# A change to a kernel

A Trainium2 kernel in raw Bass. Each change is traced through the code before it is run; then its result is given, and at the end why.

## The inputs

From the reference program:

~~~python
D_MODEL = 2048
BATCH = 1
SEQ = 256
DEPTH = 2
CHUNK = 64
N_MIXERS = 2
N_LAYERS_A = (DEPTH + 1) // 2
N_LAYERS_B = DEPTH // 2
FOX_HEADS = 16
FOX_HEAD_DIM = D_MODEL // FOX_HEADS
FOX_QKV = FOX_HEADS * FOX_HEAD_DIM
FOX_IN = 3 * FOX_QKV + FOX_HEADS
FOX_Q_BLOCK = 128
FOX_FORGET_BIAS = 3.0
SWA_Q_HEADS = 32
SWA_KV_HEADS = 4
SWA_HEAD_DIM = D_MODEL // SWA_Q_HEADS
SWA_Q = SWA_Q_HEADS * SWA_HEAD_DIM
SWA_KV = SWA_KV_HEADS * SWA_HEAD_DIM
SWA_IN = SWA_Q + 2 * SWA_KV
SWA_WINDOW = 128
SWA_WIN_CHUNKS = SWA_WINDOW // CHUNK
ROPE_THETA = 10000.0
D_FF = 11 * D_MODEL // 4
CONV_WIDTH = 3
EPS = 1e-6
kernel_name = "fox_swa_sink_convglu_hybrid"
_drawn_inputs = setup_inputs
def setup_inputs(seed: int = 0) -> dict:
    key = jax.random.key(seed)
    ks = jax.random.split(key, 17)
    def normal(k, shape, scale):
        return jax.random.normal(k, shape, jnp.float32) * scale
    out_scale = (2 * DEPTH) ** -0.5
    return {
        "x": normal(ks[0], (BATCH, SEQ, D_MODEL), 1.0),
        "attn_norm": 1.0 + normal(ks[1], (DEPTH, D_MODEL), 0.1),
        "ffn_norm": 1.0 + normal(ks[2], (DEPTH, D_MODEL), 0.1),
        "fox_w_in": normal(ks[3], (N_LAYERS_A, D_MODEL, FOX_IN), D_MODEL ** -0.5),
        "fox_f_bias": FOX_FORGET_BIAS + normal(ks[4], (N_LAYERS_A, FOX_HEADS), 0.5),
        "fox_q_norm": 1.0 + normal(ks[5], (N_LAYERS_A, FOX_HEAD_DIM), 0.1),
        "fox_k_norm": 1.0 + normal(ks[6], (N_LAYERS_A, FOX_HEAD_DIM), 0.1),
        "fox_w_out": normal(ks[7], (N_LAYERS_A, FOX_QKV, D_MODEL), FOX_QKV ** -0.5 * out_scale),
        "swa_w_in": normal(ks[8], (N_LAYERS_B, D_MODEL, SWA_IN), D_MODEL ** -0.5),
        "swa_q_norm": 1.0 + normal(ks[9], (N_LAYERS_B, SWA_HEAD_DIM), 0.1),
        "swa_k_norm": 1.0 + normal(ks[10], (N_LAYERS_B, SWA_HEAD_DIM), 0.1),
        "swa_sinks": normal(ks[11], (N_LAYERS_B, SWA_Q_HEADS), 0.5),
        "swa_w_out": normal(ks[12], (N_LAYERS_B, SWA_Q, D_MODEL), SWA_Q ** -0.5 * out_scale),
        "ffn_w_up": normal(ks[13], (DEPTH, D_MODEL, 2 * D_FF), D_MODEL ** -0.5),
        "ffn_conv_w": normal(ks[14], (DEPTH, CONV_WIDTH, D_FF), CONV_WIDTH ** -0.5),
        "ffn_conv_b": normal(ks[15], (DEPTH, D_FF), 0.02),
        "ffn_w_down": normal(ks[16], (DEPTH, D_FF, D_MODEL), D_FF ** -0.5 * out_scale),
    }
def setup_inputs(seed=0):
    import zlib
    import numpy as np
    out = dict(_drawn_inputs(seed))
    spreads = {}
    factors = {'fox_q_norm': 3.259,
     'fox_k_norm': 3.726,
     'swa_q_norm': 7.133,
     'swa_k_norm': 7.045,
     'swa_sinks': 8.0,
     'ffn_conv_b': 6.973}
    for name, (base, spread) in spreads.items():
        noise = np.random.default_rng([zlib.crc32(name.encode()), seed]).standard_normal(out[name].shape)
        drawn = base * np.exp(spread * noise) if base else spread * noise
        out[name] = __import__('jax').numpy.asarray(drawn.astype(out[name].dtype))
    for name, factor in factors.items():
        out[name] = (out[name] * factor).astype(out[name].dtype)
    return out
~~~

## The kernel

This version passes the check below. Parts that the changes do not touch are left out, as marked.

~~~python
from contextlib import ExitStack
import numpy as np
import concourse.bass as bass
from concourse import mybir
F32 = mybir.dt.float32
F32R = mybir.dt.float32r
ACT = mybir.ActivationFunctionType
ALU = mybir.AluOpType
AX_X = mybir.AxisListType.X
P = 128
D = 2048
T = 256
TT = T // P
KT = D // P
FF = 11 * D // 4
FT = FF // P
LAYERS = 2
EPS = 1e-6
FOX_H, FOX_D = 16, 128
FOX_GROUPS = FOX_H // 4
SWA_H, SWA_KV, SWA_D = 32, 4, 64
SWA_GROUPS = SWA_H // 4
CHUNK = 64
NEG = -1e30
WARM = 11
FILL = 4
RAW = 4
UNIT = 1024
GROUP4 = 8
DOWN_UNITS = FT // 2
UP_GROUPS = FF // 512
OUT_UNITS = KT * D // UNIT
U_FOX = 0
F_AT = 8
U_FOX_OUT = U_FOX + 24 * FOX_GROUPS + 2
U_FFN = [U_FOX_OUT + OUT_UNITS, 0]
U_SWA = U_FFN[0] + 2 * GROUP4 * UP_GROUPS + 4 * DOWN_UNITS
SWA_CHUNKS = 5
U_SWA_OUT = U_SWA + 8 * SWA_CHUNKS
U_FFN[1] = U_SWA_OUT + OUT_UNITS
U_END = U_FFN[1] + 2 * GROUP4 * UP_GROUPS + 4 * DOWN_UNITS
def constant_table():
    i = np.arange(P)
    parts = {}
    parts["ident"] = np.eye(P)
    parts["causal"] = np.where(i[:, None] >= i[None, :], 0.0, NEG)
    half = SWA_D // 2
    j = np.arange(SWA_D)
    inv = np.float32(10000.0) ** (-np.arange(half, dtype=np.float32) / np.float32(half))
    ang = np.arange(T, dtype=np.float32)[:, None] * inv.astype(np.float32)[j % half][None, :]
    tokens = lambda a: a.reshape(TT, P, SWA_D).transpose(1, 0, 2).reshape(P, TT * SWA_D)
    parts["cos"] = tokens(np.cos(ang))
    parts["sin"] = tokens(np.sin(ang) * np.where(j < half, -1.0, 1.0)[None, :])
    at, cols = {}, 0
    for name, a in parts.items():
        at[name] = (cols, cols + a.shape[1])
        cols += a.shape[1]
    return np.concatenate([a.astype(np.float32) for a in parts.values()], axis=1), at
def trunk(nc, x, attn_norm, ffn_norm, fox_w_in, fox_f_bias, fox_q_norm, fox_k_norm, fox_w_out,
          swa_w_in, swa_q_norm, swa_k_norm, swa_sinks, swa_w_out, ffn_w_up, ffn_conv_w,
          ffn_conv_b, ffn_w_down, out):
    table, col = constant_table()
    consts = nc.inline_tensor(table, name="const_table").ap()
    c_rows = nc.dram_tensor("c_rows", (FOX_H, T), F32, kind="Internal").ap()
    with ExitStack() as ctx:
        def sem(name):
            return ctx.enter_context(nc.semaphore(name))
        place = [nc.sbuf_base + (-nc.sbuf_base) % 512]
        def sb(name, shape, dt=F32, at=None):
            size = int(np.prod(shape[1:])) * 4
            size += -size % 32
            if at is None:
                at = place[0]
                place[0] += size
            assert at + size <= nc.sbuf_usable_end, (name, at + size)
            return nc.alloc_sbuf_tensor_at(name, shape, dt, offset=at)
        xk = sb("xk", [P, TT, D])
        hs = sb("hs", [P, KT, 2, T], F32R)
        raw = [sb(f"raw{s}", [P, UNIT]) for s in range(RAW)]
        whi = [sb(f"whi{s}", [P, UNIT], F32R) for s in range(RAW)]
        wlo = [sb(f"wlo{s}", [P, UNIT], F32R) for s in range(RAW)]
        ident = sb("ident", [P, P])
        gains = sb("gains", [P, 2 * LAYERS, KT])
        conv = sb("conv", [P, LAYERS, 4, FT])
        eps = sb("eps", [P, 1])
        rln = sb("rln", [P, T])
        rbc = sb("rbc", [P, T])
        rcol = sb("rcol", [P, TT])
        rlc = sb("rlc", [P, TT])
        ssp = sb("ssp", [P, TT, 4])
        ssum = sb("ssum", [P, TT])
        sqj = sb("sqj", [P, TT, 512])
        hf_at = place[0]
        hf = sb("hf", [P, 4, T])
        gbuf = sb("gbuf", [P, 4, T + 2])
        ybuf_at = place[0]
        ybuf = sb("ybuf", [P, 4, T])
        place[0] += -place[0] % 512
        region = place[0]
        gs = sb("gs", [P, UP_GROUPS, 4, 2, T], F32R, at=region)
        inr = [region]
        place[0] = region + FT * 2 * T * 4
        def rg(name, shape, dt=F32):
            size = int(np.prod(shape[1:])) * 4
            size += -size % 32
            inr[0] += size
            assert inr[0] <= region + FT * 2 * T * 4
            return sb(name, shape, dt, at=inr[0] - size)
# ... lines 109 to 161 left out
        ps = ctx.enter_context(nc.psum_tensor("ps", [P, 8, 512], F32))
        w_land = [sem(f"w_land{s}") for s in range(RAW)]
# ... lines 164 to 169 left out
        hi_ready = sem("hi_ready")
        lo_ready = sem("lo_ready")
        unit_done = sem("unit_done")
# ... lines 173 to 251 left out
        v_up = sem("v_up")
        v_gu = sem("v_gu")
        a_gh = sem("a_gh")
        v_glo = sem("v_glo")
        p_half = sem("p_half")
        v_out = sem("v_out")
        def rows(w, k0, kk, c0, cc):
            return w[k0 * P:(k0 + kk) * P, c0:c0 + cc].rearrange("(k p) c -> p k c", p=P)
        fox_in, swa_in = fox_w_in[0], swa_w_in[0]
        fox_cols = [0, D, 2 * D]
        F0 = 3 * D + FOX_H - P
        OUT_EARLY = 4
        SWA_OUT_EARLY = 12
        FOX_ORDER = [(g, j) for g in range(4) for j in range(8)]
        SWA_ORDER = [(g, j) for js in ((0, 1, 2, 3, 4), (5,), (6, 7)) for g in (0, 1) for j in js] + FOX_ORDER[16:]
        def fox_unit(i):
            return U_FOX + (i if i < F_AT else i + 2)
        def x_after(n, g):
            return 4 * (n - 1) + g + 1
# ... lines 271 to 335 left out
        def border_steps(units, n, last):
            steps, waiting = [], None
            for u, kind, g, j in units:
                if j == last:
                    steps.append(("res", n, g, u))
                steps.append(("unit", u, kind, g, j))
                if n <= 3 and waiting is not None:
                    steps += [("xt", n, waiting), ("prep", n, waiting)]
                    waiting = None
                if n <= 3 and j == last:
                    steps.append(("ss", n, g))
                    waiting = g
            return steps
        def out_plan(base, first, n):
            order = FOX_ORDER if n == 1 else SWA_ORDER
            return border_steps([(base + i, "o") + order[i] for i in range(first, OUT_UNITS)], n, 7)
        def down_plan(layer):
            base = U_FFN[layer] + 16 * UP_GROUPS
            return border_steps([(base + i, "d", i // DOWN_UNITS, i % DOWN_UNITS) for i in range(4 * DOWN_UNITS)],
                                2 * layer + 2, DOWN_UNITS - 1)
        def head_bank(h):
            return 4 + h % 2
        def key_start(c):
            return (0, 0, CHUNK, 2 * CHUNK)[c]
        def stats_bank(n):
            return 5 if n == 0 else 7
        def stats_no(n):
            return (1, 2, 0, 3)[n]
        def group_bank(kind, g):
            if kind in "QKV":
                return 2 * ((3 * g + "QKV".index(kind)) % 2)
            if kind == "s":
                return (2, 0, 2, 6)[g]
            return 6 if kind == "o" and g == 3 else 2 * (g % 2)
        def swa_tile(c):
            return 4 if c == 0 else 8
        def xt_banks(n, g):
            return (4, 6, 2, 4)[g] if n == 0 else 4
        def proj_banks(u):
            return 6
        def q_chunks(m):
            return qc[:, m % 2, :, :, :]
        def out_half(m, h):
            return oT[:, 2 * m:2 * m + 2, h, :].rearrange("p f (c t) -> p f c t", c=4)
        def out_acc(m):
            return ps[:, 7, :].rearrange("p (c f t) -> p f c t", c=4, f=2)
        GAIN = (0, 2, 1, 3)
        block = ctx.enter_context(nc.Block())
        @block.sync
        def _(sp):
            def load(u, src, slot):
                n = src.shape[1]
                if not isinstance(u, int) or u >= RAW:
                    sp.wait_ge(lo_ready, u - RAW + 1)
                sp.dma_start(raw[slot][:, :].rearrange("p (k c) -> p k c", k=n), src)\
                    .then_inc(w_land[slot], 16)
            def fox_load(p, i):
                u = fox_unit(24 * p + i)
                load(u, rows(fox_in, 2 * (i % 8), 2, fox_cols[i // 8] + 512 * p, 512), u % RAW)
# ... lines 395 to 425 left out
            def ffn_loads(layer):
                base = U_FFN[layer]
                with sp.Fori(0, UP_GROUPS) as i:
                    for j in range(16):
                        w = ffn_w_up[layer].rearrange("(k p) (h g c) -> p k h g c", p=P, h=2, c=512)
                        k0 = 2 * (j % 8)
                        load(base + 16 * i + j, w[:, k0:k0 + 2, j // 8, i, :], (base + j) % RAW)
                base += 16 * UP_GROUPS
                with sp.Fori(0, 2) as i:
                    for j in range(2 * DOWN_UNITS):
                        w = ffn_w_down[layer].rearrange("(k p) (i g c) -> p k i g c", p=P, i=2, c=512)
                        k0 = 2 * (j % DOWN_UNITS)
                        load(base + 2 * DOWN_UNITS * i + j, w[:, k0:k0 + 2, i, j // DOWN_UNITS, :],
                             (base + j) % RAW)
            ffn_loads(0)
            sp.wait_ge(unit_done, U_SWA - 8)
            sp.dma_start(swa_tab[:, :, :, :].rearrange("p a t d -> p (a t d)"), consts[:, col["cos"][0]:col["sin"][1]]).then_inc(s_land, 16)
            for n in range(8 * SWA_CHUNKS):
                c0 = 512 * (n // 8 - 1) if n >= 8 else D
                load(U_SWA + n, rows(swa_in, 2 * (n % 8), 2, c0, 512), (U_SWA + n) % RAW)
# ... lines 446 to 448 left out
            for q in range(4):
                if q < 3:
                    sp.wait_ge(v_x, x_after(4, q))
                for t in range(TT):
# ... lines 453 to 455 left out
                    sp.dma_start(out[0, t * P:(t + 1) * P, c], xk[:, t, c]).then_inc(o_land, 16)
            sp.wait_ge(o_land, 8 * 16)
        @block.scalar
        def _(act):
            cs = lambda name: consts[:, col[name][0]:col[name][1]]
            act.preload_act_table_set("natural_log_exp_and_others")
            act.dma_start(ident[:, :], cs("ident")).then_inc(i_land, 16)
            act.dma_start(grow[:, 0:2, :], attn_norm.rearrange("l (k p) -> k l p", p=P)).then_inc(g_land, 16)
            def conv_hi(u, slot):
                act.wait_ge(w_land[slot], 16 * (u // RAW + 1))
                if u >= RAW:
                    act.wait_ge(unit_done, u - RAW + 1)
                act.activation(whi[slot][:, :], raw[slot][:, :], ACT.Copy).then_inc(hi_ready, 1)
            def conv_hi_loop(layer, first, step, i, j):
                u0 = first + j
                act.wait_ge(w_land[u0 % RAW], (step // RAW * 16) * i + 16 * (u0 // RAW + 1))
                act.wait_ge(up_hi, step * i + (step * UP_GROUPS * layer + j + 1))
                act.activation(whi[u0 % RAW][:, :], raw[u0 % RAW][:, :], ACT.Copy).then_inc(hi_ready, 1)
            def square_x(n, g):
                c = slice(512 * g, 512 * g + 512)
# ... lines 476 to 486 left out
            def prep(n, g, part=range(4)):
                for q in part:
                    k = 4 * g + q
                    if q % 2 == 0:
                        act.wait_ge(p_xt, 8 * n + k // 2 + 1)
                    act.activation(hs[:, k, 0, :], ps[:, xt_banks(n, g) + q // 2, T * (q % 2):T * (q % 2) + T], ACT.Copy,
                                   scale=gains[:, GAIN[n], k:k + 1]).then_inc(a_hh, 1)
            def stats(n):
                b = stats_bank(n)
                act.wait_ge(p_ss, stats_no(n))
                act.activation(rln[:, :], ps[:, b, 0:T], ACT.Ln, bias=eps[:, 0:1], scale=1.0 / D).then_inc(a_rln, 1)
                act.wait_ge(a_rln, stats_no(n))
                act.activation(rbc[:, :], rln[:, :], ACT.Exp, scale=-0.5).then_inc(a_r, 1)
            def step(s):
# ... lines 501 to 504 left out
                elif kind == "ss":
                    square_x(n, s[2])
                elif kind == "prep":
                    prep(n, s[2])
                elif kind == "stats":
                    stats(n)
                elif kind == "rcol":
                    act.wait_ge(v_ss, n + 1)
                    act.activation(rlc[:, :], ssum[:, :], ACT.Ln, bias=eps[:, 0:1], scale=1.0 / D).then_inc(a_rlc, 1)
                    act.wait_ge(a_rlc, n // 2 + 1)
                    act.activation(rcol[:, :], rlc[:, :], ACT.Exp, scale=-0.5).then_inc(a_rc, 1)
                elif kind == "f1":
                    act.wait_ge(unit_done, U_FOX + F_AT + 2)
                    act.wait_ge(f_land, 4 * 16)
                    act.activation(fe[96:128, :], ps[0:32, 6, 0:T], ACT.Copy)
                    act.activation(fz[96:128, :], ps[96:128, 6, 0:T], ACT.Copy).then_inc(a_fz, 1)
                elif kind == "f2":
                    act.wait_ge(v_f, 7)
# ... lines 523 to 653 left out
            def ffn(layer):
                base, it0 = U_FFN[layer], UP_GROUPS * layer
                def up_group(i, first):
                    for j in range(16):
                        conv_hi_loop(layer, base + RAW, 16, i, j)
                        if first and j == 0:
                            prep(2 * layer + 1, 3)
                        if first and j == 3:
                            stats(2 * layer + 1)
                            act.preload_act_table_set("silu_and_others")
                        if j == 7:
                            act.wait_ge(unit_done, 16 * i + (base + 8))
                            act.wait_ge(v_tap, 3 * i + (3 * it0 + 1))
                            act.activation(gbuf[:, :, 2:T + 2], ps[:, 0:4, 0:T], ACT.Copy).then_inc(a_g, 1)
                        if j == 11:
                            act.wait_ge(v_tap, 3 * i + (3 * it0 + 4))
                            act.activation(ybuf[:, :, :], ybuf[:, :, :], ACT.Silu).then_inc(a_silu, 1)
                        if j == 15:
                            act.wait_ge(unit_done, 16 * i + (base + 16))
                            act.wait_ge(v_glo, i + (it0 + 1))
                            act.activation(hf[:, :, :], ps[:, 4:8, 0:T], ACT.Copy).then_inc(a_u, 1)
                            act.wait_ge(v_gu, i + (it0 + 1))
                            act.activation(gs[:, i, :, 0, :], hf[:, :, :], ACT.Copy).then_inc(a_gh, 1)
                up_group(0, True)
                with act.Fori(1, UP_GROUPS) as i:
                    up_group(i, False)
                act.preload_act_table_set("natural_log_exp_and_others")
                for s in down_plan(layer):
                    step(s)
# ... lines 683 to 700 left out
        def _(pool):
            pool.wait_ge(unit_done, U_SWA)
            pool.memset(prs[:, :, 0:2, CHUNK:P], 0.0).then_inc(g_zero, 1)
        @block.vector
        def _(dve):
            tt = dve.tensor_tensor
            def conv_lo(u):
                slot = u % RAW
                dve.wait_ge(hi_ready, u + 1)
                if U_FOX + F_AT <= u < U_FOX + F_AT + 2:
                    cols = lambda buf, c: buf[slot][:, :].rearrange("p (k c) -> p k c", c=P)[:, :, c:c + FOX_H]
                    tt(cols(whi, FOX_H), cols(raw, P - FOX_H), cols(whi, P - FOX_H).bitcast(F32), ALU.subtract).then_inc(lo_ready, 1)
                    return
                tt(wlo[slot][:, :], raw[slot][:, :], whi[slot][:, :].bitcast(F32), ALU.subtract).then_inc(lo_ready, 1)
            def conv_lo_loop(first, step_, i, j):
                u0 = first + j
                slot = u0 % RAW
                dve.wait_ge(hi_ready, step_ * i + (u0 + 1))
                dve.wait_ge(unit_done, step_ * i + (u0 - RAW + 1))
                tt(wlo[slot][:, :], raw[slot][:, :], whi[slot][:, :].bitcast(F32), ALU.subtract).then_inc(lo_ready, 1)
            def residual(n, g, u):
                b = group_bank(("o", "d", "s", "d")[n - 1], g)
                c = slice(512 * g, 512 * g + 512)
                if n == 4 and g == 3:
                    for t in range(TT):
                        dve.wait_ge(p_half if t == 0 else unit_done, 1 if t == 0 else u + 1)
                        tt(xk[:, t, c], xk[:, t, c], ps[:, b + t, :], ALU.add).then_inc(v_out, 1)
                else:
                    dve.wait_ge(unit_done, u + 1)
                    tt(xk[:, :, c], xk[:, :, c], ps[:, b:b + 2, :], ALU.add).then_inc(v_x, 1)
            def prep(n, g, part=range(4)):
                for q in part:
                    k = 4 * g + q
                    if q % 2 == 0:
                        dve.wait_ge(a_hh, KT * n + k + 2)
                    dve.scalar_tensor_tensor(hs[:, k, 1, :], ps[:, xt_banks(n, g) + q // 2, T * (q % 2):T * (q % 2) + T],
                                             gains[:, GAIN[n], k:k + 1], hs[:, k, 0, :].bitcast(F32),
                                             ALU.mult, ALU.subtract).then_inc(v_hl, 1)
            def step(s):
                kind, n = s[0], s[1]
                if kind == "unit":
                    if n + RAW < U_END:
                        conv_lo(n + RAW)
                elif kind == "res":
                    residual(n, s[2], s[3])
                elif kind == "prep":
                    prep(n, s[2])
                elif kind == "tab":
                    dve.wait_ge(p_tab, 2)
                    dve.tensor_copy(gains[:, 2:4, :], ps[:, 6, 8 * FT:8 * FT + 2 * KT].rearrange("p (n k) -> p n k", k=KT))
                    dve.tensor_copy(conv[:, :, :, :], ps[:, 6, 0:8 * FT].rearrange("p (l w f) -> p l w f", l=LAYERS, w=4)).then_inc(v_tab, 1)
                elif kind == "sum":
                    dve.wait_ge(a_ss, 4 * n + 4)
# ... lines 754 to 904 left out
            def ffn(layer):
                base, it0 = U_FFN[layer], UP_GROUPS * layer
                rms4 = rbc[:, None, :].to_broadcast([P, 4, T])
                def up_group(i, first):
                    for j in range(16):
                        conv_lo_loop(base + RAW, 16, i, j)
                        if first and j == 0:
                            prep(2 * layer + 1, 3)
                        if first and j == 1:
                            step(("sum", 2 * layer + 1))
                        if j == 7:
                            dve.wait_ge(a_g, i + (it0 + 1))
                            tt(gbuf[:, :, 2:T + 2], gbuf[:, :, 2:T + 2], ps[:, 0:4, T:2 * T], ALU.add).then_inc(v_gate, 1)
                            dve.wait_ge(v_gate, i + (it0 + 2))
                            dve.wait_ge(a_r, stats_no(2 * layer + 1))
                            tt(gbuf[:, :, 2:T + 2], gbuf[:, :, 2:T + 2], rms4, ALU.mult).then_inc(v_gr, 1)
                            dve.wait_ge(v_gr, i + (it0 + 1))
                            taps = conv[:, layer, :, :].rearrange("p w (i f) -> p w i f", f=4)
                        if 7 <= j < 10:
                            w = j - 7
                            if w:
                                dve.wait_ge(v_tap, 3 * i + (3 * it0 + w + 1))
                            for f in range(4):
                                c = lambda m: taps[:, m, i, f:f + 1]
                                if w == 0:
                                    last = dve.tensor_scalar(ybuf[:, f, :], gbuf[:, f, 0:T], c(0), c(3), ALU.mult, ALU.add)
                                else:
                                    last = dve.scalar_tensor_tensor(ybuf[:, f, :], gbuf[:, f, w:w + T], c(w),
                                                                    ybuf[:, f, :], ALU.mult, ALU.add)
                            last.then_inc(v_tap, 1)
                        if j == 13:
                            dve.wait_ge(a_silu, i + (it0 + 1))
                            tt(ybuf[:, :, :], ybuf[:, :, :], rms4, ALU.mult).then_inc(v_yr, 1)
                        if j == 15:
                            dve.wait_ge(a_u, i + (it0 + 1))
                            tt(hf[:, :, :], hf[:, :, :], ps[:, 4:8, T:2 * T], ALU.add).then_inc(v_up, 1)
                            dve.wait_ge(v_up, i + (it0 + 2))
                            dve.wait_ge(v_yr, i + (it0 + 1))
                            tt(hf[:, :, :], hf[:, :, :], ybuf[:, :, :], ALU.mult).then_inc(v_gu, 1)
                            dve.wait_ge(a_gh, i + (it0 + 1))
                            tt(gs[:, i, :, 1, :], hf[:, :, :], gs[:, i, :, 0, :].bitcast(F32), ALU.subtract).then_inc(v_glo, 1)
                up_group(0, True)
                with dve.Fori(1, UP_GROUPS) as i:
                    up_group(i, False)
                for s in down_plan(layer):
                    step(s)
            dve.memset(ones_t[:, :], 1.0).then_inc(v_set, 1)
            for free in (v_gate, v_up, v_tap, v_glo):
                dve.sem_inc(free, 1)
            dve.memset(eps[:, :], EPS).then_inc(v_set, 1)
            dve.memset(gbuf[:, :, 0:2], 0.0).then_inc(v_set, 1)
            dve.memset(fb[96:128, :], 0.0).then_inc(v_set, 1)
            dve.wait_ge(v_set, 4)
# ... lines 958 to 974 left out
        def _(pe):
            def mm_hi(slot, kj, f, width, moving, bank, first, last=False):
                c = (kj * width + f) * P
                return pe.matmul(ps[:, bank, :], whi[slot][:, c:c + P], moving.rearrange("p h t -> p (h t)"),
                                 start=first, stop=last)
            def mm_lo(slot, kj, f, width, moving, bank, last):
                c = (kj * width + f) * P
                return pe.matmul(ps[:, bank, 0:T], wlo[slot][:, c:c + P], moving[:, 0, :], start=False, stop=last)
            def mm_x(slot, w, kj, src, h, t, bank, first, last):
                return pe.matmul(ps[:, bank + t, :], src[:, h, t * P:(t + 1) * P], w[slot][:, 512 * kj:512 * kj + 512],
                                 start=first, stop=last)
            def token_unit(s):
                _, u, kind, g, j = s
                slot, b, ends = u % RAW, group_bank("s" if kind == "o" and u >= U_SWA else kind, g), FT if kind == "d" else KT
                src = lambda k: {"o": oT, "d": gs}.get(kind, hs)[:, k, :, :] if kind != "d" else gs[:, k // 4, k % 4, :, :]
                if j == 0:
                    free_group(s)
                for k in (2 * j, 2 * j + 1):
                    if kind == "o" and u < U_FFN[0]:
                        if g == 0:
                            pe.wait_ge(v_ol, k + 1)
                    elif kind == "o":
                        if g < 2:
                            pe.wait_ge(s_ol, k // 2 + 1)
                    elif kind == "W" and g == 0:
                        pe.wait_ge(v_hl, 2 * KT + k + 1)
                    elif kind == "Q" and g == 0:
                        pe.wait_ge(v_hl, k + 1)
                    elif kind == "d" and g == 0:
                        pe.wait_ge(v_glo, UP_GROUPS * (0 if u < U_SWA else 1) + k // 4 + 2)
                if u == U_END - 1:
                    pe.wait_ge(lo_ready, u + 1)
                    for t in range(TT):
                        for kj in range(2):
                            k = 2 * j + kj
                            mm_x(slot, whi, kj, src(k), 0, t, b, False, False)
                            mm_x(slot, whi, kj, src(k), 1, t, b, False, False)
                            last = mm_x(slot, wlo, kj, src(k), 0, t, b, False, kj == 1)
                        last.then_inc(unit_done if t else p_half, 1)
                    return
                pe.wait_ge(hi_ready, u + 1)
                for kj in range(2):
                    k = 2 * j + kj
                    for t in range(TT):
                        mm_x(slot, whi, kj, src(k), 0, t, b, k == 0, False)
                        mm_x(slot, whi, kj, src(k), 1, t, b, False, False)
                pe.wait_ge(lo_ready, u + 1)
                for kj in range(2):
                    k = 2 * j + kj
                    for t in range(TT):
                        last = mm_x(slot, wlo, kj, src(k), 0, t, b, False, k == ends - 1)
                last.then_inc(unit_done, 1)
            def free_group(s):
                _, u, kind, g, j = s
                n = 1 if u < U_FFN[0] else 2 if u < U_SWA else 3 if u < U_FFN[1] else 4
                if kind in "QKV":
                    c = 3 * g + "QKV".index(kind) - 2
                    if c >= 0 and c % 3 == 2:
                        pe.wait_ge(f_v, c // 3 + 1)
                    elif c >= 0:
                        pe.wait_ge(f_qn, 2 * (c // 3) + c % 3 + 1)
                    return
                if kind == "W":
                    pe.wait_ge(*((v_x, x_after(2, 2)), (v_x, x_after(2, 3)), (a_kz, 1), (w_qe, 2), (w_qe, 4))[g])
                    if g == 2:
                        pe.wait_ge(a_v, 1)
                    return
                if n == 3:
                    if g < 3:
                        pe.wait_ge(*((w_qe, 6), (w_qe, 8), (v_x, x_after(3, 0)))[g])
                    else:
                        pe.wait_ge(s_ptc, KT)
                        pe.wait_ge(s_ol, SWA_GROUPS)
                    return
                if g >= 2:
                    pe.wait_ge(v_x, x_after(n, g - 2))
                if kind == "d":
                    if g == 0:
                        pe.wait_ge(v_gate, UP_GROUPS * (n // 2) + 1)
                elif g == 0:
                    pe.wait_ge(f_qn, 2 * FOX_GROUPS)
                elif g == 1:
                    pe.wait_ge(f_v, FOX_GROUPS)
                elif g == 3:
                    pe.wait_ge(a_pt, FOX_H)
                    pe.wait_ge(f_qe, 4 * FOX_GROUPS)
            def transposes(n, g):
                if n:
                    pe.wait_ge(v_x, x_after(n, g))
                    pe.wait_ge(v_hl, KT * n + 4 * g - (4 if g == 0 else 0))
                    if n == 2 and g == 0:
                        pe.wait_ge(v_up, UP_GROUPS + 1)
                else:
                    pe.wait_ge(x_land[g], TT * 16)
                    if g == 2:
                        pe.wait_ge(v_tab, 1)
                for q in range(4):
                    k = 4 * g + q
                    for t in range(TT):
                        last = pe.transpose(ps[:, xt_banks(n, g) + q // 2, T * (q % 2) + t * P:T * (q % 2) + (t + 1) * P],
                                            xk[:, t, k * P:(k + 1) * P], ident[:, :])
                    if q % 2:
                        last.then_inc(p_xt, 1)
            def unit(s):
                _, u, kind, g, j = s
                if kind in "odQKVW":
                    token_unit(s)
                    return
                pe.wait_ge(lo_ready, u + 1)
                slot, b = u % RAW, proj_banks(u)
                if j == 0:
                    pe.wait_ge(v_tab, 2)
                for kj in range(8):
                    k = 8 * j + kj
                    pe.wait_ge(v_hl, k + 1)
                    last = mm_hi(slot, kj, 0, 1, hs[:, k, :, :], b, k == 0, k == KT - 1)
                last.then_inc(unit_done, 1)
            def step(s):
                kind, n = s[0], s[1]
# ... lines 1094 to 1187 left out
            def mean_square(n):
                b = stats_bank(n)
                pe.wait_ge(v_ss, n + 1)
                for t in range(TT):
                    last = pe.matmul(ps[:, b, t * P:(t + 1) * P], ssum[:, t:t + 1].to_broadcast([P, P]), ident[:, :],
                                     start=True, stop=True)
                last.then_inc(p_ss, 1)
            def ffn(layer):
                base, it0, n0 = U_FFN[layer], UP_GROUPS * layer, KT * (2 * layer + 1)
                pe.wait_ge(v_x, x_after(2 * layer + 1, 2))
                def up_group(i, first):
                    for j in range(16):
                        b = 4 * (j // 8)
                        if j == 0:
                            pe.wait_ge(v_gate, i + (it0 + 1))
                        if j == 8:
                            pe.wait_ge(v_up, i + (it0 + 1))
                        if first and j == 4:
                            mean_square(2 * layer + 1)
                        if first and j == 8:
                            pe.wait_ge(a_rln, stats_no(2 * layer + 1))
                            pe.wait_ge(v_x, x_after(2 * layer + 1, 3))
                        row = 1 if first else RAW
                        if j % row:
                            continue
                        order = [(kj, f) for kj in range(2) for f in range(4)]
                        for j2 in range(j, j + row):
                            pe.wait_ge(hi_ready, 16 * i + (base + j2 + 1))
                            for kj, f in order:
                                k = 2 * (j2 % 8) + kj
                                if j < 8:
                                    pe.wait_ge(v_hl, n0 + k + 1)
                                last = mm_hi((base + j2) % RAW, kj, f, 4, hs[:, k, :, :], b + f, k == 0)
                            last.then_inc(up_hi, 1)
                        for j2 in range(j, j + row):
                            pe.wait_ge(lo_ready, 16 * i + (base + j2 + 1))
                            for kj, f in order:
                                k = 2 * (j2 % 8) + kj
                                last = mm_lo((base + j2) % RAW, kj, f, 4, hs[:, k, :, :], b + f, k == KT - 1)
                            last.then_inc(unit_done, 1)
                        if first and j == 0:
                            transposes(2 * layer + 1, 3)
                up_group(0, True)
                with pe.Fori(1, UP_GROUPS) as i:
                    up_group(i, False)
                for s in down_plan(layer):
                    step(s)
# ... lines 1235 to 1251 left out
_INS = ["x", "attn_norm", "ffn_norm", "fox_w_in", "fox_f_bias", "fox_q_norm", "fox_k_norm", "fox_w_out",
        "swa_w_in", "swa_q_norm", "swa_k_norm", "swa_sinks", "swa_w_out", "ffn_w_up", "ffn_conv_w",
        "ffn_conv_b", "ffn_w_down"]
def kernel(**inputs):
# ... lines 1256 to 1259 left out
    for name in _INS:
        a = np.ascontiguousarray(inputs[name])
        arrays[f"in_{name}"] = a
        args.append(nc.dram_tensor(f"in_{name}", a.shape, mybir.dt.from_np(a.dtype), kind="ExternalInput").ap())
    args.append(nc.dram_tensor("out_x", (1, T, D), F32, kind="ExternalOutput").ap())
# ... lines 1265 to 1268 left out
~~~

## The check

Each version is built for the chip and then run in the instruction-level simulator with its race detector on. The run must end, and the outputs must be finite and agree with the reference within bounds. A version can fail by a data race, a semaphore race, a deadlock, NaN or inf, wrong values, a read of memory that it has not written, or a refusal by the build. The simulator fills memory that was never written with NaN and refuses most reads of bytes that still belong to an earlier tile.

## Change 1, to the kernel above

~~~diff
--- before.py
+++ after.py
@@ -39,6 +39,37 @@
 U_SWA_OUT = U_SWA + 8 * SWA_CHUNKS
 U_FFN[1] = U_SWA_OUT + OUT_UNITS
 U_END = U_FFN[1] + 2 * GROUP4 * UP_GROUPS + 4 * DOWN_UNITS
+SEVEN = 6
+SEVEN_K = [2 * s for s in range(SEVEN)]
+PLAIN_K = [k for k in range(DOWN_UNITS) if k not in SEVEN_K]
+def down_order():
+    order, left = [], [list(PLAIN_K), list(PLAIN_K)]
+    def plain(c, n):
+        for _ in range(n):
+            k = left[c].pop(0)
+            order.extend((("d", 2 * c, k), ("d", 2 * c + 1, k)))
+    def seven(c, s):
+        order.extend((("s", c, SEVEN_K[s]), ("t", c, SEVEN_K[s])))
+    def rest(c, n):
+        ks = [left[c].pop(0) for _ in range(n)]
+        order.extend([("d", 2 * c, k) for k in ks] + [("d", 2 * c + 1, k) for k in ks])
+    plain(0, 3)
+    for s in range(SEVEN):
+        seven(0, s)
+        if s < SEVEN - 1:
+            plain(0, 2)
+    rest(0, len(left[0]))
+    rest(1, 2)
+    for s in range(SEVEN):
+        seven(1, s)
+        plain(1, 1)
+    rest(1, len(left[1]))
+    assert len(order) == 4 * DOWN_UNITS
+    return order
+DOWN_ORDER = down_order()
+FIRST_OF = [min(i for i, s in enumerate(DOWN_ORDER) if s[:2] == ("d", g)) for g in range(4)]
+LAST_OF = [max(i for i, s in enumerate(DOWN_ORDER) if s[:2] == ("d", g)) for g in range(4)]
+LAST_SEVEN = [max(i for i, s in enumerate(DOWN_ORDER) if s[:2] == ("t", c)) for c in range(2)]
 def constant_table():
     i = np.arange(P)
     parts = {}
@@ -75,7 +106,6 @@
             assert at + size <= nc.sbuf_usable_end, (name, at + size)
             return nc.alloc_sbuf_tensor_at(name, shape, dt, offset=at)
         xk = sb("xk", [P, TT, D])
-        hs = sb("hs", [P, KT, 2, T], F32R)
         raw = [sb(f"raw{s}", [P, UNIT]) for s in range(RAW)]
         whi = [sb(f"whi{s}", [P, UNIT], F32R) for s in range(RAW)]
         wlo = [sb(f"wlo{s}", [P, UNIT], F32R) for s in range(RAW)]
@@ -90,11 +120,22 @@
         ssp = sb("ssp", [P, TT, 4])
         ssum = sb("ssum", [P, TT])
         sqj = sb("sqj", [P, TT, 512])
+        place[0] += -place[0] % 512
+        hs_at = place[0]
+        hs = sb("hs", [P, KT, 2, T], F32R)
         hf_at = place[0]
         hf = sb("hf", [P, 4, T])
-        gbuf = sb("gbuf", [P, 4, T + 2])
         ybuf_at = place[0]
         ybuf = sb("ybuf", [P, 4, T])
+        gbuf = sb("gbuf", [P, 4, T + 2])
+        xs = sb("xs", [P, SEVEN, 3, 2, P], F32R, at=hs_at)
+        tsum_at = hs_at + SEVEN * 3 * 2 * P * 4
+        tsum = sb("tsum", [P, 4, 512], at=tsum_at)
+        thi = sb("thi", [P, 4, 512], F32R, at=tsum_at + 8192)
+        tlo = sb("tlo", [P, 4, 512], F32R, at=tsum_at + 16384)
+        xf = sb("xf", [P, SEVEN, 2, T], at=tsum_at)
+        xc = sb("xc", [P, SEVEN, 4, P], at=tsum_at + SEVEN * 2 * T * 4)
+        assert tsum_at + 24576 <= place[0]
         place[0] += -place[0] % 512
         region = place[0]
         gs = sb("gs", [P, UP_GROUPS, 4, 2, T], F32R, at=region)
@@ -255,6 +296,15 @@
         v_glo = sem("v_glo")
         p_half = sem("p_half")
         v_out = sem("v_out")
+        v_xf = sem("v_xf")
+        v_xc = sem("v_xc")
+        a_xh = sem("a_xh")
+        v_xs = sem("v_xs")
+        v_t = sem("v_t")
+        a_th = sem("a_th")
+        v_tl = sem("v_tl")
+        t_done = sem("t_done")
+        v_e = sem("v_e")
         def rows(w, k0, kk, c0, cc):
             return w[k0 * P:(k0 + kk) * P, c0:c0 + cc].rearrange("(k p) c -> p k c", p=P)
         fox_in, swa_in = fox_w_in[0], swa_w_in[0]
@@ -350,9 +400,34 @@
             order = FOX_ORDER if n == 1 else SWA_ORDER
             return border_steps([(base + i, "o") + order[i] for i in range(first, OUT_UNITS)], n, 7)
         def down_plan(layer):
-            base = U_FFN[layer] + 16 * UP_GROUPS
-            return border_steps([(base + i, "d", i // DOWN_UNITS, i % DOWN_UNITS) for i in range(4 * DOWN_UNITS)],
-                                2 * layer + 2, DOWN_UNITS - 1)
+            base, n, steps = U_FFN[layer] + 16 * UP_GROUPS, 2 * layer + 2, []
+            for i, (kind, g, k) in enumerate(DOWN_ORDER):
+                u = base + i
+                steps += {0: [("xf", layer)], 1: [("xc", layer)], 2: [("xs", layer)]}.get(i, [])
+                for c in range(2):
+                    at = i - LAST_SEVEN[c]
+                    if at in (1, 2):
+                        steps.append(("ev", n, c, at - 1, base + LAST_SEVEN[c]))
+                if i in LAST_OF:
+                    steps.append(("res", n, g, u))
+                steps.append(("unit", u, kind, g, k))
+                if n == 2:
+                    if i in LAST_OF:
+                        steps.append(("ss", n, g))
+                    at = i - LAST_SEVEN[1]
+                    if at in (3, 5):
+                        steps += [("xt", n, at // 4), ("prep", n, at // 4)]
+                    if i == LAST_OF[2] + 1:
+                        steps += [("xt", n, 2), ("prep", n, 2)]
+            return steps
+        def seven_no(layer, c, k):
+            return 2 * SEVEN * layer + SEVEN * c + SEVEN_K.index(k)
+        def seven_kind(u):
+            for layer in range(LAYERS):
+                i = u - U_FFN[layer] - 16 * UP_GROUPS
+                if 0 <= i < 4 * DOWN_UNITS and DOWN_ORDER[i][0] != "d":
+                    return DOWN_ORDER[i][0], seven_no(layer, *DOWN_ORDER[i][1:])
+            return None, None
         def head_bank(h):
             return 4 + h % 2
         def key_start(c):
@@ -431,12 +506,9 @@
                         k0 = 2 * (j % 8)
                         load(base + 16 * i + j, w[:, k0:k0 + 2, j // 8, i, :], (base + j) % RAW)
                 base += 16 * UP_GROUPS
-                with sp.Fori(0, 2) as i:
-                    for j in range(2 * DOWN_UNITS):
-                        w = ffn_w_down[layer].rearrange("(k p) (i g c) -> p k i g c", p=P, i=2, c=512)
-                        k0 = 2 * (j % DOWN_UNITS)
-                        load(base + 2 * DOWN_UNITS * i + j, w[:, k0:k0 + 2, i, j // DOWN_UNITS, :],
-                             (base + j) % RAW)
+                for i, (kind, g, k) in enumerate(DOWN_ORDER):
+                    col = {"d": g, "s": 2 * g, "t": 2 * g + 1}[kind]
+                    load(base + i, rows(ffn_w_down[layer], 2 * k, 2, 512 * col, 512), (base + i) % RAW)
             ffn_loads(0)
             sp.wait_ge(unit_done, U_SWA - 8)
             sp.dma_start(swa_tab[:, :, :, :].rearrange("p a t d -> p (a t d)"), consts[:, col["cos"][0]:col["sin"][1]]).then_inc(s_land, 16)
@@ -465,6 +537,15 @@
                 act.wait_ge(w_land[slot], 16 * (u // RAW + 1))
                 if u >= RAW:
                     act.wait_ge(unit_done, u - RAW + 1)
+                kind, m = seven_kind(u)
+                if kind == "t":
+                    act.activation(whi[slot][:, 512:1024], raw[slot][:, 512:1024], ACT.Copy).then_inc(hi_ready, 1)
+                    act.wait_ge(v_t, 4 * m + 4)
+                    if m:
+                        act.wait_ge(v_tl, m)
+                        act.wait_ge(t_done, m)
+                    act.activation(thi[:, :, :], tsum[:, :, :], ACT.Copy).then_inc(a_th, 1)
+                    return
                 act.activation(whi[slot][:, :], raw[slot][:, :], ACT.Copy).then_inc(hi_ready, 1)
             def conv_hi_loop(layer, first, step, i, j):
                 u0 = first + j
@@ -508,6 +589,10 @@
                     prep(n, s[2])
                 elif kind == "stats":
                     stats(n)
+                elif kind == "xs":
+                    act.wait_ge(v_xc, 4 * n + 4)
+                    act.activation(xs[:, :, :, 0, :], xc[:, :, 0:3, :], ACT.Copy)
+                    act.activation(gs[:, 0:SEVEN, 0, 0, P:T], xc[:, :, 3, :], ACT.Copy).then_inc(a_xh, 1)
                 elif kind == "rcol":
                     act.wait_ge(v_ss, n + 1)
                     act.activation(rlc[:, :], ssum[:, :], ACT.Ln, bias=eps[:, 0:1], scale=1.0 / D).then_inc(a_rlc, 1)
@@ -711,7 +796,45 @@
                     cols = lambda buf, c: buf[slot][:, :].rearrange("p (k c) -> p k c", c=P)[:, :, c:c + FOX_H]
                     tt(cols(whi, FOX_H), cols(raw, P - FOX_H), cols(whi, P - FOX_H).bitcast(F32), ALU.subtract).then_inc(lo_ready, 1)
                     return
+                kind, m = seven_kind(u)
+                if kind == "s":
+                    seven_sums(u, m)
+                if kind == "t":
+                    half = slice(512, 1024)
+                    tt(wlo[slot][:, half], raw[slot][:, half], whi[slot][:, half].bitcast(F32), ALU.subtract).then_inc(lo_ready, 1)
+                    dve.wait_ge(a_th, m + 1)
+                    tt(tlo[:, :, :], tsum[:, :, :], thi[:, :, :].bitcast(F32), ALU.subtract).then_inc(v_tl, 1)
+                    return
                 tt(wlo[slot][:, :], raw[slot][:, :], whi[slot][:, :].bitcast(F32), ALU.subtract).then_inc(lo_ready, 1)
+            def seven_sums(u, m):
+                first, second = raw[u % RAW], raw[(u + 1) % RAW]
+                b11, b21 = first[:, 0:512], first[:, 512:1024]
+                b12, b22 = second[:, 0:512], second[:, 512:1024]
+                dve.wait_ge(w_land[u % RAW], 16 * (u // RAW + 1))
+                dve.wait_ge(w_land[(u + 1) % RAW], 16 * ((u + 1) // RAW + 1))
+                tt(tsum[:, 0, :], b11, b12, ALU.add).then_inc(v_t, 1)
+                tt(tsum[:, 1, :], b12, b22, ALU.add).then_inc(v_t, 1)
+                dve.wait_ge(v_t, 4 * m + 1)
+                tt(tsum[:, 2, :], tsum[:, 0, :], b22, ALU.add).then_inc(v_t, 1)
+                dve.wait_ge(v_t, 4 * m + 3)
+                tt(tsum[:, 3, :], tsum[:, 2, :], b21, ALU.add).then_inc(v_t, 1)
+            def seven_out(n, c, part, u):
+                e0, q = 7 * (2 * (n // 2 - 1) + c), lambda b: ps[:, b, :]
+                c1, c2 = (slice(512 * g, 512 * g + 512) for g in (2 * c, 2 * c + 1))
+                if part == 0:
+                    dve.wait_ge(unit_done, u + 1)
+                    tt(tsum[:, 0, :], q(6), q(4), ALU.subtract).then_inc(v_e, 1)
+                    tt(xk[:, 0, c1], xk[:, 0, c1], q(4), ALU.add).then_inc(v_e, 1)
+                    dve.wait_ge(v_e, e0 + 1)
+                    tt(tsum[:, 1, :], tsum[:, 0, :], q(5), ALU.add).then_inc(v_e, 1)
+                    tt(xk[:, 1, c1], xk[:, 1, c1], q(7), ALU.add).then_inc(v_e, 1)
+                else:
+                    dve.wait_ge(v_e, e0 + 3)
+                    tt(xk[:, :, c2], xk[:, :, c2], tsum[:, 1:2, :].to_broadcast([P, TT, 512]), ALU.add).then_inc(v_e, 1)
+                    dve.wait_ge(v_e, e0 + 4)
+                    tt(xk[:, 1, c1], xk[:, 1, c1], tsum[:, 0, :], ALU.subtract).then_inc(v_e, 1)
+                    dve.wait_ge(v_e, e0 + 5)
+                    tt(xk[:, 1, c2], xk[:, 1, c2], q(7), ALU.subtract).then_inc(v_e, 1)
             def conv_lo_loop(first, step_, i, j):
                 u0 = first + j
                 slot = u0 % RAW
@@ -721,6 +844,8 @@
             def residual(n, g, u):
                 b = group_bank(("o", "d", "s", "d")[n - 1], g)
                 c = slice(512 * g, 512 * g + 512)
+                if n % 2 == 0:
+                    dve.wait_ge(v_e, 7 * (2 * (n // 2 - 1) + g // 2 + 1))
                 if n == 4 and g == 3:
                     for t in range(TT):
                         dve.wait_ge(p_half if t == 0 else unit_done, 1 if t == 0 else u + 1)
@@ -743,6 +868,27 @@
                         conv_lo(n + RAW)
                 elif kind == "res":
                     residual(n, s[2], s[3])
+                elif kind == "ev":
+                    seven_out(n, s[2], s[3], s[4])
+                elif kind == "xf":
+                    dve.wait_ge(unit_done, U_FFN[n] + 16 * UP_GROUPS)
+                    dve.wait_ge(v_glo, UP_GROUPS * (n + 1) + 1)
+                    part = lambda h: gs[:, 0:SEVEN, 0:2, h, :].bitcast(F32)
+                    tt(xf[:, :, :, :], part(0), part(1), ALU.add).then_inc(v_xf, 1)
+                elif kind == "xc":
+                    a11, a21, a12, a22 = (xf[:, :, f, t * P:t * P + P] for f in range(2) for t in range(TT))
+                    n1, s3, s4, s1 = (xc[:, :, i, :] for i in range(4))
+                    dve.wait_ge(v_xf, n + 1)
+                    tt(s1, a21, a22, ALU.subtract).then_inc(v_xc, 1)
+                    tt(s3, a11, a21, ALU.subtract).then_inc(v_xc, 1)
+                    dve.wait_ge(v_xc, 4 * n + 1)
+                    tt(n1, a11, s1, ALU.subtract).then_inc(v_xc, 1)
+                    dve.wait_ge(v_xc, 4 * n + 3)
+                    tt(s4, a12, n1, ALU.subtract).then_inc(v_xc, 1)
+                elif kind == "xs":
+                    dve.wait_ge(a_xh, n + 1)
+                    tt(xs[:, :, :, 1, :], xc[:, :, 0:3, :], xs[:, :, :, 0, :].bitcast(F32), ALU.subtract)
+                    tt(gs[:, 0:SEVEN, 0, 1, P:T], xc[:, :, 3, :], gs[:, 0:SEVEN, 0, 0, P:T].bitcast(F32), ALU.subtract).then_inc(v_xs, 1)
                 elif kind == "prep":
                     prep(n, s[2])
                 elif kind == "tab":
@@ -943,6 +1089,8 @@
                             tt(hf[:, :, :], hf[:, :, :], ybuf[:, :, :], ALU.mult).then_inc(v_gu, 1)
                             dve.wait_ge(a_gh, i + (it0 + 1))
                             tt(gs[:, i, :, 1, :], hf[:, :, :], gs[:, i, :, 0, :].bitcast(F32), ALU.subtract).then_inc(v_glo, 1)
+                if layer:
+                    dve.memset(gbuf[:, :, 0:2], 0.0)
                 up_group(0, True)
                 with dve.Fori(1, UP_GROUPS) as i:
                     up_group(i, False)
@@ -983,11 +1131,49 @@
             def mm_x(slot, w, kj, src, h, t, bank, first, last):
                 return pe.matmul(ps[:, bank + t, :], src[:, h, t * P:(t + 1) * P], w[slot][:, 512 * kj:512 * kj + 512],
                                  start=first, stop=last)
+            def seven_unit(s):
+                _, u, kind, c, k = s
+                layer, i = (0 if u < U_SWA else 1), k // 2
+                m, slot = seven_no(layer, c, k), u % RAW
+                first, last = k == SEVEN_K[0], k == SEVEN_K[-1]
+                w = lambda buf, kj: buf[slot][:, 512 * kj:512 * kj + 512]
+                sums = lambda buf, a: buf[:, a, :]
+                act_in = lambda f, t: (lambda h: gs[:, i, f, h, t * P:t * P + P])
+                mixed = lambda a: (lambda h: xs[:, i, a, h, :])
+                def product(bank, x, hi, lo, start, stop):
+                    pe.matmul(ps[:, bank, :], x(0), hi, start=start, stop=False)
+                    pe.matmul(ps[:, bank, :], x(1), hi, start=False, stop=False)
+                    return pe.matmul(ps[:, bank, :], x(0), lo, start=False, stop=stop)
+                pe.wait_ge(hi_ready, u + 1)
+                pe.wait_ge(lo_ready, u + 1)
+                if kind == "s":
+                    if first:
+                        pe.wait_ge(v_xs, layer + 1)
+                        pe.wait_ge(v_up, UP_GROUPS * (layer + 1) + 1)
+                        if c:
+                            pe.wait_ge(v_e, 7 * (2 * layer + c))
+                    product(4, act_in(0, 0), w(whi, 0), w(wlo, 0), first, last)
+                    product(0, act_in(1, 0), w(whi, 1), w(wlo, 1), False, False).then_inc(unit_done, 1)
+                    return
+                product(2, mixed(2), w(whi, 1), w(wlo, 1), False, False)
+                pe.wait_ge(a_th, m + 1)
+                pe.wait_ge(v_tl, m + 1)
+                product(5, act_in(0, 1), sums(thi, 0), sums(tlo, 0), first, last)
+                product(7, mixed(1), sums(thi, 1), sums(tlo, 1), first, last)
+                product(6, mixed(0), sums(thi, 2), sums(tlo, 2), first, last)
+                product(1, act_in(1, 1), sums(thi, 3), sums(tlo, 3), False, False).then_inc(t_done, 1)
+                pe.sem_inc(unit_done, 1)
             def token_unit(s):
                 _, u, kind, g, j = s
-                slot, b, ends = u % RAW, group_bank("s" if kind == "o" and u >= U_SWA else kind, g), FT if kind == "d" else KT
+                if kind in "st":
+                    seven_unit(s)
+                    return
+                at = u - U_FFN[0 if u < U_SWA else 1] - 16 * UP_GROUPS
+                opens = at == FIRST_OF[g] if kind == "d" else j == 0
+                closes = at == LAST_OF[g] if kind == "d" else j == KT // 2 - 1
+                slot, b = u % RAW, group_bank("s" if kind == "o" and u >= U_SWA else kind, g)
                 src = lambda k: {"o": oT, "d": gs}.get(kind, hs)[:, k, :, :] if kind != "d" else gs[:, k // 4, k % 4, :, :]
-                if j == 0:
+                if opens:
                     free_group(s)
                 for k in (2 * j, 2 * j + 1):
                     if kind == "o" and u < U_FFN[0]:
@@ -1016,13 +1202,13 @@
                 for kj in range(2):
                     k = 2 * j + kj
                     for t in range(TT):
-                        mm_x(slot, whi, kj, src(k), 0, t, b, k == 0, False)
+                        mm_x(slot, whi, kj, src(k), 0, t, b, opens and kj == 0, False)
                         mm_x(slot, whi, kj, src(k), 1, t, b, False, False)
                 pe.wait_ge(lo_ready, u + 1)
                 for kj in range(2):
                     k = 2 * j + kj
                     for t in range(TT):
-                        last = mm_x(slot, wlo, kj, src(k), 0, t, b, False, k == ends - 1)
+                        last = mm_x(slot, wlo, kj, src(k), 0, t, b, False, closes and kj == 1)
                 last.then_inc(unit_done, 1)
             def free_group(s):
                 _, u, kind, g, j = s
@@ -1064,6 +1250,7 @@
                     pe.wait_ge(v_hl, KT * n + 4 * g - (4 if g == 0 else 0))
                     if n == 2 and g == 0:
                         pe.wait_ge(v_up, UP_GROUPS + 1)
+                        pe.wait_ge(v_e, 7 * 2)
                 else:
                     pe.wait_ge(x_land[g], TT * 16)
                     if g == 2:
@@ -1077,7 +1264,7 @@
                         last.then_inc(p_xt, 1)
             def unit(s):
                 _, u, kind, g, j = s
-                if kind in "odQKVW":
+                if kind in "odstQKVW":
                     token_unit(s)
                     return
                 pe.wait_ge(lo_ready, u + 1)
~~~

### Trace

1. Hunks in order.
- Constants: `SEVEN = 6`, `DOWN_ORDER`, `FIRST_OF`, `LAST_OF`, `LAST_SEVEN`.
- Layout: `hs` moves to an aligned `hs_at`; `gbuf` now follows `ybuf`; `xs`, `tsum`, `thi`, `tlo`, `xf`, `xc` overlay that stretch.
- Nine semaphores are added, then a new `down_plan`, `seven_no` and `seven_kind`.
- Sync: the down loads follow `DOWN_ORDER`.
- Scalar: a "t" form of `conv_hi`, and step "xs".
- Vector: `seven_sums`, `seven_out`, steps "xf", "xc", "xs", `v_e` in `residual`, and a `gbuf` memset in layer 1.
- PE: `seven_unit` on banks 4-7 and 0-2, `opens`/`closes`, and a `v_e` wait in `transposes`.

2. Order. `DOWN_UNITS` = 22, so `PLAIN_K` has 16 entries: 1, 3, 5, 7, 9, 11, 12..21. Column 0 has 6 plain units, then pairs at 6/7, 12/13, up to 36/37, and a rest at 38..43. Column 1 has rest 44..47, pairs 48/49 to 68/69, plain 70/71, and rest 72..87. The total is 88. `FIRST_OF` = 0, 1, 44, 46; `LAST_OF` = 40, 43, 79, 87; `LAST_SEVEN` = 37, 69. Units 0..3, converted by the dynamic loop, are plain.

3. Arithmetic. xf yields a11, a21, a12, a22 in (f, t) order. s1 = a21-a22, s3 = a11-a21, n1 = a11-s1, s4 = a12-n1. The sums are b11+b12, b12+b22, S = b11+b12+b22, and S+b21. U = q6-q4 = a11(b12+b22)+(a22-a21)S.
- C11: bank 0 + q4 = a12b21+a11b11.
- C21: bank 1 + q7 - U = a22b21+a21b11.
- C12: bank 2 + U + q5 = a11b12+a12b22.
- C22: bank 3 + U + q5 - q7 = a21b12+a22b22.

All four are right. The overwritten half, `gs[:, 0:SEVEN, 0, :, P:T]`, is s1, which bank 5 wants. Plain units j = 1, 3, 5 read f = 2, 3 only, and a21 itself is not needed again.

4. Bytes. `xs` takes 18432, ending at `tsum_at`. The three sum buffers take 24576, ending at hs_at+43008. hs+hf+ybuf is 40960 and `gbuf` is 4128, ending at 45088, so the assert holds. Does `tlo` damage the zero columns of `gbuf`? It covers its first 2048 bytes, hence f = 0 and 1. `dve.memset(gbuf[:, :, 0:2], 0.0)` runs before layer 1 reads them, with several Vector waits between. xf and xc are 12288 each and fill the same 24576.

5. Space. Before `hs`, 74016 rounds to 74240; adding 45088 gives 119328, then 119808, and adding 90112 gives 209920. The old sum was 209408, so growth is 512. Base and lines 109 to 161 are unseen, so the total cannot be formed, nor can the tiles laid at `hf_at` and `ybuf_at` be checked.

6. Setup order. "xf" waits `unit_done` for all up units, and `v_glo` 12 (layer 0) or 23 (layer 1), each counting the initial 1. That covers the PE reads of `hs` and the last uses of `hf`. "xc" waits `v_xf`, then 4n+1 for s1 and 4n+3 for n1. Scalar waits 4n+4 before overwriting `xs` and s1; Vector waits `a_xh`; PE waits `v_xs` at the first pair. The first Scalar copy has no increment, but ScalarE is strict FIFO and the second carries one.

7. Sums. At m = 0, m = 6 and m = 23, the four `v_t` increments reach 4m+4. Scalar waits `v_tl` m and `t_done` m before rewriting `thi`. Vector writes `tlo` only after `a_th` m+1, which follows that `t_done` wait. `tsum` is rewritten after `a_th`. Could the wait on raw slot u+1 hang? Its load needs `lo_ready` of unit u-3, already given.

8. Accumulators. Banks 0/1 and 2/3 are opened by units 0/1 and 44/46 before any pair with start=False. Banks 4-7 get start at s = 0 of each column, after `v_up` 12 or 23, and for c = 1 after `v_e` 7 or 21. `seven_out` gives 4+3 = 7 increments. Residuals at 40, 43, 79, 87 keep `v_x` in order. Transposes at 72, 74, 80 wait `v_e` 14 before banks 4/5, and their `p_xt` follows the matmuls reading `xs`, so writing `hs` again is ordered.

9. Signals of a pair. The "s" unit ends with `.then_inc(unit_done, 1)` on a matmul. The "t" unit ends with:
`product(1, act_in(1, 1), sums(thi, 3), sums(tlo, 3), False, False).then_inc(t_done, 1)`
`pe.sem_inc(unit_done, 1)`
Is the second increment tied to completion of the 15 matmuls before it? The last matmul's completion goes to `t_done`. The standalone increment follows with no wait on `t_done` and no drain. The Trainium skill's PSUM page says that semaphore operations run on the sequencer, which waits only for prior instructions to be dispatched, and that an increment on a trailing one is no completion signal. TensorE's queue is 64 deep, so 15 matmuls fit.

10. Who relies on it? Take unit 7, slot (base+7) % RAW. `conv_hi` of unit 11 does `act.wait_ge(unit_done, u - RAW + 1)`, base+8, then writes `whi` of that slot. The PE reader is `product(2, mixed(2), w(whi, 1), ...)` in unit 7. Unit 11 is plain, so `t_done` is not waited. A load and conversion of unit 11 may already be waiting, so this count alone guards `whi`. `wlo` follows through `hi_ready`.

11. A second reliance is `seven_out` part 0: `dve.wait_ge(unit_done, u + 1)` with u = base+37, then reads of `q(6)`, `q(4)`, `q(5)`, `q(7)`. If the count precedes completion, Vector reads banks 6 and 7 while PE writes them. No `t_done` wait covers this either. `unit_done` is also mixed: unit 6's matmul increment and unit 7's sequencer increment may land in either order, so a wait for base+7 may be met by the wrong one.

12. Does another wait close it? The PE waits `a_th` and `v_tl` before four of the products, not after them. The next `unit_done` increments come from matmuls, but base+8 does not need one. The earlier `dve.sem_inc(free, 1)` only hands out initial credits and guards no output. How this simulator executes `pe.sem_inc` behind queued matmuls is not printed.

13. Other points. `col` in `ffn_loads` is local to that nested function, and `consts` indexing outside keeps the table. The end path at `U_END - 1` is unit ("d", 3, 21), as needed. `opens`/`closes` for "o" and "QKVW" reproduce k == 0 and k == 15.

14. Weighing. Algebra, counts, overlays and deadlock checks close. The one open place is `pe.sem_inc(unit_done, 1)`, first met at unit 7 through the rewrite of `whi`, later at the bank reads. Unordered access outranks the mixed count as the likely report. If the check takes the increment as ordered after the matmuls, the version would pass. The forecast is a data race, with moderate confidence.

Verdict before the run: it fails with a data race (chance of passing: 45 in 100).

### Result

The version was refused by the build.

~~~text
AssertionError: tensor_tensor: in0 and in1 cannot both be in PSUM; an instruction reads at most one non-scalar input from PSUM (copy one to SBUF first)
  line 1118, in _: ffn(0)
  line 1098, in ffn: step(s)
  line 872, in step: seven_out(n, s[2], s[3], s[4])
  line 826, in seven_out: tt(tsum[:, 0, :], q(6), q(4), ALU.subtract).then_inc(v_e, 1)
~~~

## Trying a fix

The build refuses `tt(tsum[:, 0, :], q(6), q(4), ALU.subtract)`, which the change added in `seven_out` (line 826): `in0` and `in1` are both slices of `ps`, and a Vector instruction may take one tensor input from PSUM. The other sums and updates of `seven_out` take one. The repair copies `q(4)` into `tsum[:, 0, :]`, waits, then subtracts it from `q(6)` in place, with no new buffer. The copy adds one `v_e` increment, so a column gives 5+3 = 8; later waits and all three multiples of 7 must follow. The refusal comes before any run and leaves step 9's fault untested. `pe.sem_inc(unit_done, 1)` is not tied to completion, so it is mended too: the bank 2 product goes last and its matmul carries `unit_done`.

~~~diff
--- before.py
+++ after.py
@@ -820,19 +820,21 @@
                 tt(tsum[:, 3, :], tsum[:, 2, :], b21, ALU.add).then_inc(v_t, 1)
             def seven_out(n, c, part, u):
-                e0, q = 7 * (2 * (n // 2 - 1) + c), lambda b: ps[:, b, :]
+                e0, q = 8 * (2 * (n // 2 - 1) + c), lambda b: ps[:, b, :]
                 c1, c2 = (slice(512 * g, 512 * g + 512) for g in (2 * c, 2 * c + 1))
                 if part == 0:
                     dve.wait_ge(unit_done, u + 1)
-                    tt(tsum[:, 0, :], q(6), q(4), ALU.subtract).then_inc(v_e, 1)
+                    dve.tensor_copy(tsum[:, 0, :], q(4)).then_inc(v_e, 1)
                     tt(xk[:, 0, c1], xk[:, 0, c1], q(4), ALU.add).then_inc(v_e, 1)
                     dve.wait_ge(v_e, e0 + 1)
+                    tt(tsum[:, 0, :], q(6), tsum[:, 0, :], ALU.subtract).then_inc(v_e, 1)
+                    dve.wait_ge(v_e, e0 + 3)
                     tt(tsum[:, 1, :], tsum[:, 0, :], q(5), ALU.add).then_inc(v_e, 1)
                     tt(xk[:, 1, c1], xk[:, 1, c1], q(7), ALU.add).then_inc(v_e, 1)
                 else:
-                    dve.wait_ge(v_e, e0 + 3)
+                    dve.wait_ge(v_e, e0 + 4)
                     tt(xk[:, :, c2], xk[:, :, c2], tsum[:, 1:2, :].to_broadcast([P, TT, 512]), ALU.add).then_inc(v_e, 1)
-                    dve.wait_ge(v_e, e0 + 4)
+                    dve.wait_ge(v_e, e0 + 5)
                     tt(xk[:, 1, c1], xk[:, 1, c1], tsum[:, 0, :], ALU.subtract).then_inc(v_e, 1)
-                    dve.wait_ge(v_e, e0 + 5)
+                    dve.wait_ge(v_e, e0 + 6)
                     tt(xk[:, 1, c2], xk[:, 1, c2], q(7), ALU.subtract).then_inc(v_e, 1)
             def conv_lo_loop(first, step_, i, j):
@@ -846,5 +848,5 @@
                 c = slice(512 * g, 512 * g + 512)
                 if n % 2 == 0:
-                    dve.wait_ge(v_e, 7 * (2 * (n // 2 - 1) + g // 2 + 1))
+                    dve.wait_ge(v_e, 8 * (2 * (n // 2 - 1) + g // 2 + 1))
                 if n == 4 and g == 3:
                     for t in range(TT):
@@ -1152,9 +1154,8 @@
                         pe.wait_ge(v_up, UP_GROUPS * (layer + 1) + 1)
                         if c:
-                            pe.wait_ge(v_e, 7 * (2 * layer + c))
+                            pe.wait_ge(v_e, 8 * (2 * layer + c))
                     product(4, act_in(0, 0), w(whi, 0), w(wlo, 0), first, last)
                     product(0, act_in(1, 0), w(whi, 1), w(wlo, 1), False, False).then_inc(unit_done, 1)
                     return
-                product(2, mixed(2), w(whi, 1), w(wlo, 1), False, False)
                 pe.wait_ge(a_th, m + 1)
                 pe.wait_ge(v_tl, m + 1)
@@ -1163,5 +1164,5 @@
                 product(6, mixed(0), sums(thi, 2), sums(tlo, 2), first, last)
                 product(1, act_in(1, 1), sums(thi, 3), sums(tlo, 3), False, False).then_inc(t_done, 1)
-                pe.sem_inc(unit_done, 1)
+                product(2, mixed(2), w(whi, 1), w(wlo, 1), False, False).then_inc(unit_done, 1)
             def token_unit(s):
                 _, u, kind, g, j = s
@@ -1251,5 +1252,5 @@
                     if n == 2 and g == 0:
                         pe.wait_ge(v_up, UP_GROUPS + 1)
-                        pe.wait_ge(v_e, 7 * 2)
+                        pe.wait_ge(v_e, 8 * 2)
                 else:
                     pe.wait_ge(x_land[g], TT * 16)
~~~

Each `tt` now reads at most one PSUM tensor, and every `v_e` wait follows the eighth increment. `t_done` still comes after the four products that read `thi` and `tlo`, while `unit_done` covers all five. No buffer or unit count changes. The refusal stopped the build before the PE code, so a left-out `step` branch, a tile in the unseen lines laid over `hs`, or the numeric bound may still fail. Those unknowns hold the chance down. Chance of passing: 66 in 100.

The patched version failed with a data race.

~~~text
RaceCondition: Single-core race (core 0)
WRITE(tsum_78) without proper synchronization with prior op READ(tsum_78) which is DVE instruction #838, but this WRITE is only synchronized with DVE instructions through #837.
Prior Instruction I-4787 : DVE TensorTensor wait:S[a_th]>=7 out=[dt.float32r@tlo_80_set:[[2048, 128], [1, 2048]]] in=[dt.float32@tsum_78_set:[[2048, 128], [1, 2048]], dt.float32@thi_79_set:[[2048, 128], [1, 2048]]] op=AluOpType.subtract  update:S[v_tl]++1
Current Instruction I-4795 : DVE TensorTensor wait:S[w_land3]>=1440 out=[dt.float32@tsum_78_set:[[2048, 128], [1, 512]]] in=[dt.float32@raw2_52_set:[[1024, 128], [1, 512]], dt.float32@raw3_53_set:[[1024, 128], [1, 512]]] op=AluOpType.add  update:S[v_t]++1
~~~

### A second try, on top of the first

The PSUM refusal is gone: the first cause held, and a second fault that it hid now shows. The prior instruction writes `tlo` and reads all of `tsum`; its `a_th` wait of 7 makes it m = 6. The current one is the first `tt` of `seven_sums` at m = 7, which rewrites `tsum[:, 0, :]`. Vector is known complete only through #837, and the read is #838. In column 1 `plain(1, 1)` puts the next "s" three units after a "t". Its latest `hi_ready` wait rests on `unit_done` for a unit at least four back, ahead of the PE's `v_tl` wait for that pair. Column 0 has five units between these two and passed. `seven_sums` has to wait for `v_tl` m before rewriting. A wait there covers every pair without changing the order of units.

~~~diff
--- before.py
+++ after.py
@@ -813,4 +813,6 @@
                 dve.wait_ge(w_land[u % RAW], 16 * (u // RAW + 1))
                 dve.wait_ge(w_land[(u + 1) % RAW], 16 * ((u + 1) // RAW + 1))
+                if m:
+                    dve.wait_ge(v_tl, m)
                 tt(tsum[:, 0, :], b11, b12, ALU.add).then_inc(v_t, 1)
                 tt(tsum[:, 1, :], b12, b22, ALU.add).then_inc(v_t, 1)
~~~

Before pair m exactly m `tlo` subtractions have been issued on Vector, and each adds one to `v_tl`, so the wait names the reported read and cannot deadlock. The later sums follow the same wait. The evacuations read `tsum` too, but `residual` waits for their eighth `v_e` first. Layer 1, the `gbuf` memset over old `tlo` bytes, left-out tiles and the numeric bound remain untried and carry the remaining risk. Chance of passing: 70 in 100.

The patched version passed the check.

The passing run confirms the legal subtraction and the ordered reuse of `tsum`, and the patch cures both faults for the check; nothing ran on a chip. No run tested the `unit_done` hunk alone. The patch keeps the whole change. Four corrections: of "the other sums and updates of `seven_out`", the two updates that take `tsum` read no PSUM tensor; "all three multiples of 7" are four; "every `v_e` wait follows the eighth increment" fails for the waits inside `seven_out`; "five units between" is four, units 8 to 11.

## Why change 1 failed

A VectorE instruction takes at most one tensor input from PSUM, as the build states and the Trainium skill's page on PSUM does too. Before the change, `residual` paired each accumulator with `xk` in SBUF, so it never subtracted one bank from another.

The race adds a second rule. Between two compute instructions, the check accepts a rewrite of a buffer only after a wait or an explicit drain that covers its last reader, even where reader and writer are both Vector instructions. The cover may come through another engine, as it did within column 0 through `unit_done` and the PE's `v_tl` wait.

On a chip. The build refuses this version, so no program exists and nothing reaches a chip.

The trace in hindsight. The algebra of step 3 holds, but the step wrote "U = q6-q4" without asking where the two inputs lie. Step 8 counted the increments of `seven_out` and step 11 listed its bank reads, again without asking whether each instruction was legal. Step 14 was therefore wrong to call `pe.sem_inc(unit_done, 1)` the one open place.

Step 7 let `tsum` be "rewritten after `a_th`". That covers Scalar's read into `thi`, not Vector's own read into `tlo`, and the second run reported exactly that read. The `tsum` reads of `seven_out` are covered by the `v_e` wait in `residual`.

The suspicion of steps 9 to 12 rests on a printed line but could only show after a build, so it could not come first. Both runs of patched code had already moved `unit_done` onto the last matmul, so no run shows what the check says of the standalone increment. The patched version keeps `t_done` on the last product that reads `thi` and `tlo`.

To carry over. When a change adds Vector arithmetic that combines several matmul accumulators, resolve every tensor input of each two-input instruction to its memory and check that at most one is in PSUM, before tracing the algebra or the semaphores. Then, for each reused buffer, find a wait that covers every last reader, those on the writing engine included.
